# A change to a kernel

A Trainium2 kernel in raw Bass. Each change is traced through the code before it is run; then its result is given, and at the end why.

## The inputs

From the reference program:

~~~python
D_MODEL = 1024
BATCH = 1
SEQ = 512
DEPTH = 1
CHUNK = 64
CONV_CH = D_MODEL
CONV_WIDTH = 31
SG_WIDTH = D_MODEL
SG_HEADS = 8
SG_HEAD_DIM = SG_WIDTH // SG_HEADS
SG_BLOCK = 128
N_GROUPS = 4
EXPERTS_PER_GROUP = 8
N_EXPERTS = N_GROUPS * EXPERTS_PER_GROUP
TOP_K = 2
D_EXPERT = D_MODEL // 2
EXPERT_BLOCK = 256
IN_COLS = 2 * CONV_CH + 2 * SG_WIDTH + 2 * D_MODEL
EPS = 1e-6
N_HEADS_A = 8
HEAD_DIM_A = 64
N_IDX_HEADS = 16
IDX_DIM = 64
TOPK_MAX = 256
N_HEADS_B = 8
QK_NOPE_DIM = 64
QK_ROPE_DIM = 32
V_DIM_B = 64
Q_LORA = 384
KV_LORA = 256
D_MIX = N_HEADS_A * HEAD_DIM_A + N_HEADS_B * V_DIM_B
D_FF = 2816
ROPE_THETA = 10000.0
Q_BLOCK = 128
PROJ_SIZES = (
    N_HEADS_A * HEAD_DIM_A,
    HEAD_DIM_A,
    HEAD_DIM_A,
    N_IDX_HEADS * IDX_DIM,
    IDX_DIM,
    N_IDX_HEADS,
    Q_LORA,
    KV_LORA,
    QK_ROPE_DIM,
)
D_PROJ = sum(PROJ_SIZES)
_drawn_inputs = setup_inputs
def setup_inputs(seed=0):
    out = dict(first_inputs(seed))
    for name, value in second_inputs(seed + 1).items():
        if name != "x":
            out[name + "_2"] = value
    return out
def setup_inputs(seed=0):
    import zlib
    import numpy as np
    out = dict(_drawn_inputs(seed))
    spreads = {}
    factors = {'conv_ln_g': 2.897,
     'sg_ln_g': 3.708,
     'sg_ln_b': 3.307,
     'b_sg': 4.55,
     'b_router_group': 3.818,
     'b_router_expert': 4.312,
     'g_q_lat_2': 5.801,
     'g_kv_lat_2': 3.269,
     'g_ffn2_2': 3.158}
    for name, (base, spread) in spreads.items():
        noise = np.random.default_rng([zlib.crc32(name.encode()), seed]).standard_normal(out[name].shape)
        drawn = base * np.exp(spread * noise) if base else spread * noise
        out[name] = __import__('jax').numpy.asarray(drawn.astype(out[name].dtype))
    for name, factor in factors.items():
        out[name] = (out[name] * factor).astype(out[name].dtype)
    return out
~~~

## The kernel

This version passes the check below. Parts that the changes do not touch are left out, as marked.

~~~python
from contextlib import ExitStack
import numpy as np
import concourse.bass as bass
from concourse import mybir
P = 128
T = 512
TT = T // P
D = 1024
KT = D // P
EPS = 1e-6
CONV_W = 31
PAD = CONV_W - 1
# ... lines 13 to 21 left out
PASSES = (TOP * T) // CAP + EXPERTS
FF = 2816
FT = FF // P
HALF = D // 2
BIG = 1.0e5
NEG = -1.0e30
FAR = -3.0e38
MARK = -3.3e38
AWAY = 99.0
HA, HDA, HI, HB = 8, 64, 16, 8
NOPE, ROPE, VB = 64, 32, 64
# ... lines 33 to 38 stand in the diff
CK, CN = 2, 512
# ... lines 40 to 48 left out
C_WO, G_WO = 64, 16
C_UP = [72, 166]
G_UP = [18, 38]
N_UP = 11
C_DN = [116, 210]
G_DN = [29, 49]
C_MIX, G_MIX, N_MIX = 138, 31, 5
C_MO, G_MO = 158, 36
ROWS_G = (G_WO, G_DN[0], G_MO, G_DN[1])
TURNED = (19, 32, 39)
K_ID, K_ONE, K_UP, K_RA, K_RB = 0, 128, 256, 384, 512
K_CB = 640
K_IOTA = 1152
K_TOK = 1216
K_HALF = 1220
# ... lines 64 to 71 stand in the diff
    c[:, K_UP:K_UP + P] = p[:, None] < p[None, :]
    def rotation(starts, half):
        m = np.zeros((P, P), np.float32)
        for s in starts:
            for j in range(half):
                m[s + half + j, s + j] = -1
                m[s + j, s + half + j] = 1
        return m
# ... lines 80 to 87 left out
        return np.arange(T, dtype=np.float32)[None, :] * inv.astype(np.float32)[:, None]
    a = angles(HDA)[p % (HDA // 2)]
    c[:, K_CA:K_CA + T], c[:, K_SA:K_SA + T] = np.cos(a), np.sin(a)
    b = angles(ROPE)[p % (ROPE // 2)]
# ... lines 92 to 97 stand in the diff
        def sb(name, n, dt=F32):
            return ctx.enter_context(nc.sbuf_tensor(name, [P, n], dt))
        def sem(name):
            return ctx.enter_context(nc.semaphore(name))
        NR = GROUPS + EXPERTS
        const = sb("const", K_N)
# ... lines 104 to 120 left out
        whi_ = sb("w_hi", SPLIT * CK * CN, F32R)
        wlo_ = sb("w_lo", SPLIT * CK * CN, F32R)
        stat_mean = sb("stat_mean", T)
        stat_std = sb("stat_std", T)
        eps_col = eps_t[:, 0:1]
        sq_ = sb("sq", 2 * T)
        junk = sb("unused_squares", T)
        def tiles(t, n=T):
            return t[:, :].rearrange("p (k n) -> p k n", n=n)
        xT, sq = tiles(xT_), tiles(sq_)
        raw = raw_[:, :].rearrange("p (s k n) -> p s k n", s=RAW, k=CK)
        whi = whi_[:, :].rearrange("p (s k n) -> p s k n", s=SPLIT, k=CK)
        wlo = wlo_[:, :].rearrange("p (s k n) -> p s k n", s=SPLIT, k=CK)
# ... lines 134 to 157 left out
        with ExitStack() as c1:
            hhi_ = c1.enter_context(nc.sbuf_tensor("h_hi", [P, KT * T], F32R))
            hlo_ = c1.enter_context(nc.sbuf_tensor("h_lo", [P, KT * T], F32R))
            with nc.sbuf_tensor("arena1", [P, AR + 112], F32) as ar1:
                pass
            row_weight, small = ar1[:, AR:AR + PASSES + 4], ar1[:, AR + PASSES + 4:AR + 112]
            with ExitStack() as c2:
                ahi_ = c2.enter_context(nc.sbuf_tensor("act_hi", [P, FT * T], F32R))
                alo_ = c2.enter_context(nc.sbuf_tensor("act_lo", [P, FT * T], F32R))
                gated_ = c2.enter_context(nc.sbuf_tensor("gated", [P, 4 * T], F32))
            with ExitStack() as c3:
                c3.enter_context(nc.sbuf_tensor("branch_lead", [P, 8448], F32))
                shi_ = c3.enter_context(nc.sbuf_tensor("branch_hi", [P, KT * T], F32R))
                slo_ = c3.enter_context(nc.sbuf_tensor("branch_lo", [P, KT * T], F32R))
            with ExitStack() as c4:
# ... lines 173 to 179 stand in the diff
            pass
        hhi, hlo = tiles(hhi_), tiles(hlo_)
        ahi, alo = tiles(ahi_), tiles(alo_)
        shi, slo = tiles(shi_), tiles(slo_)
        ohi, olo = tiles(ohi_), tiles(olo_)
# ... lines 185 to 187 left out
        APW = PAD + T
# ... lines 189 to 217 left out
        psum = ctx.enter_context(nc.psum_tensor("psum", [P, 8, T], F32))
# ... lines 219 to 227 left out
        w_hi = sem("w_hi_ready")
        w_lo = sem("w_lo_ready")
        w_used = sem("w_used")
# ... lines 231 to 272 left out
        def group_read(eng, g):
            if g >= 0:
                eng.wait_ge(evac[g % 2], seen(g))
        chain = {"d": 0}
        def dlink(eng, ins):
            chain["d"] += 1
            ins.then_inc(dchain, 1)
            eng.wait_ge(dchain, chain["d"])
        cnt = dict.fromkeys(("sq_act", "sq_pe", "inverse"), 0)
        cnt["rsq"], cnt["rroot"], cnt["mean"] = 5 * TT, TT + 3, 3
        def square(eng, src, gain=1.0):
# ... lines 284 to 287 left out
        def squares(eng, src, tile_wait, n=KT, gain=None):
# ... lines 289 to 291 left out
        def sum_squares(eng, b, n=KT):
# ... lines 293 to 297 left out
        def root(eng, b, width=D):
# ... lines 299 to 309 left out
        def turn_half(eng, bt, half, ready=None):
# ... lines 311 to 353 left out
        def spread_read(eng, n, bt):
# ... lines 355 to 366 stand in the diff
                if k == spread_at:
                    spread(eng, n - 3, bt)
        def load_chunk(eng, c, slot, src, second=None, n2=0):
            if not isinstance(c, int) or c >= RAW:
                eng.wait_ge(w_lo, c - RAW + 1)
            if second is None:
                eng.dma_start(raw[:, slot, :, :], src).then_inc(w_raw[slot], 16)
# ... lines 374 to 401 stand in the diff
            mm.then_inc(w_used, 1)
        def mul_group(eng, c0, g, xh, xl, i=0, step=0):
# ... lines 404 to 487 left out
        def pool_block1(pool):
# ... lines 489 to 491 left out
            pool.wait_ge(sg_in, 48)
# ... lines 493 to 498 stand in the diff
            tiles_ = [(a, t) for t in range(TT) for a in range(CK)] if last else [(a, t) for a in range(CK) for t in range(TT)]
# ... lines 500 to 508 stand in the diff
        def pe_block1(pe):
# ... lines 510 to 627 left out
            for g in (G_WO, G_WO + 1):
                group_read(pe, g - 2)
# ... lines 630 to 636 stand in the diff
                        for q in range(4):
# ... lines 638 to 922 left out
        def residual_rows(dve, stage, half, used, scale=None, ts=range(TT)):
# ... lines 924 to 980 left out
        late = raw_[:, 2560:2560 + PASSES * EXPERTS].rearrange("p (n e) -> p n e", e=EXPERTS)
# ... lines 982 to 1375 left out
            pool.sem_inc(moe["done"], 1)
# ... lines 1377 to 1414 left out
        def pe_ffn(pe, j):
# ... lines 1416 to 1421 left out
            for half in range(2):
                g = G_DN[j] + half
# ... lines 1424 to 1430 stand in the diff
        def act_ffn(act, j):
# ... lines 1432 to 1482 left out
        def dve_ffn(dve, j):
# ... lines 1484 to 1557 left out
            for n in range(SPLIT, 2 * N_UP):
# ... lines 1559 to 1561 left out
                if n == N_UP + 3:
                    mean_of_first(dve, 8 * TT if j == 0 else 12 * TT)
# ... lines 1564 to 1580 stand in the diff
        w_uv = ar3[:, 11520:12544].rearrange("p (k n) -> p k n", k=2)
        kB = tiles(ar3[:, 12544:16640])
        vB = tiles(ar3[:, 16640:18688])
        qi = tiles(ar3[:, 18688:22784])
        qB = qi
# ... lines 1586 to 1626 stand in the diff
                slot = (C_MIX + k) % RAW
                sp.dma_start(raw[:, slot, :, dst:dst + n], wv[:, 2 * (k % 4):2 * (k % 4) + 2, src:src + n]).then_inc(s, 16)
            with nc.allow_non_contiguous_dma(reason="narrow columns"):
# ... lines 1630 to 1637 stand in the diff
                    load_chunk(sp, C_MIX + 4 * g + k, (C_MIX + k) % RAW, wv[:, 2 * k:2 * k + 2, c:c + CN])
            for k in range(12, 16):
                sp.wait_ge(w_lo, C_MIX + k - RAW + 1)
# ... lines 1641 to 1647 stand in the diff
                    sp.dma_start(part[:, k, :].rearrange("p (h f) -> p h f", f=NOPE),
                                 wkv[k][:, :, o:o + NOPE]).then_inc(mx["w_ukv_in"], 16)
            for k in range(4):
                load_chunk(sp, C_MIX + 16 + k, (C_MIX + k) % RAW, wv[:, 2 * k:2 * k + 2, C_QA:C_QA + CN])
# ... lines 1652 to 1668 stand in the diff
                lhs, rhs = qB[0:HQ, h, b * P:b * P + P], kB[0:HQ, h, 0:S]
# ... lines 1670 to 1677 left out
        def turn_p(pe, u):
# ... lines 1679 to 1683 left out
            for t in range(b + 1):
                mm = pe.transpose(psum[:, 2 + u % 2, t * P:t * P + P], p_buf[u % NP][:, t * P:t * P + P], ident)
# ... lines 1686 to 1693 stand in the diff
                    o = j * 64
                    lhs = vB[:, t, (h + j) * VB:(h + j + 1) * VB] if kind == "B" else kv_tok[:, t, 0:HDA]
                    mm = pe.matmul(psum[o:o + 64, 4 + h // 2, b * P:b * P + P], lhs, pT_buf[(u + j) % NT][:, t * P:t * P + P],
# ... lines 1697 to 1707 stand in the diff
                for t in range(TT):
                    mm = pe.transpose(psum[:, 7, t * P:t * P + P], mixb[:, KV, t * P:t * P + P], ident)
                mm.then_inc(mx["kv_t"], 1)
            def index_pair(p):
                q, b = idx_pairs[p]
# ... lines 1713 to 1721 stand in the diff
                    rows = slice(64 * j, 64 * j + 64)
# ... lines 1723 to 1729 stand in the diff
                    if k in (2, 4):
                        mm.then_inc(sq_u, 1)
            for c in range(4, 4 * N_MIX):
# ... lines 1733 to 1735 left out
                if c == 8:
# ... lines 1737 to 1754 stand in the diff
                if c == 17:
                    sum_latents()
            pe.wait_ge(mx["w_ukv_in"], 64)
            pe.wait_ge(mx["lat"], 5)
            for q in range(HB // 2):
# ... lines 1760 to 1791 stand in the diff
                elif u < len(units) and u % 2 == 0:
                    scores(pe, u)
                    scores(pe, u + 1)
                if 5 <= u < len(units) + 5:
# ... lines 1796 to 1814 stand in the diff
            square_half(act, 1, 1, (TT - 1,))
# ... lines 1816 to 1818 left out
            for k in range(3, 6):
# ... lines 1820 to 1826 stand in the diff
                    mx["kv_tok"], 1)
# ... lines 1828 to 1859 left out
            for h in range(HB):
                act.wait_ge(mx["k_nope"], h // 2 + 1)
                half = slice(h % 2 * NOPE, h % 2 * NOPE + NOPE)
                act.activation(kB[0:NOPE, h, :], psum[half, h // 2, :], ACT.Copy).then_inc(mx["k_nope_in"], 1)
# ... lines 1864 to 1872 stand in the diff
                act.activation(p_buf[u % NP][:, 0:P * (b + 1)], p_buf[u % NP][:, 0:P * (b + 1)], ACT.Exp,
# ... lines 1874 to 1879 left out
            def p_t(u):
                b = units[u][2]
                act.wait_ge(at_["p_t"], u + 1)
                if u >= NT:
# ... lines 1884 to 1893 stand in the diff
                if 1 <= u < len(units) + 1:
# ... lines 1895 to 1903 stand in the diff
                    square_half(act, 2, 0, range(TT))
# ... lines 1905 to 1922 stand in the diff
            def sine(r):
                kind = ropes[r][1]
                dve.wait_ge(mx["rot"], r + 1)
                if r >= 3:
                    dve.wait_ge(mx["rope"], r - 2)
# ... lines 1928 to 1942 stand in the diff
                        sine(r)
                    if r > rs[0]:
                        rotated(r - 1)
            def accumulate(q):
                if q == 0:
                    dve.wait_ge(mx["kv_tok"], 2)
                for j in range(2):
                    for i, b in enumerate((3, 2, 1)):
                        dve.wait_ge(mx["relu"], 3 * q + i + 1)
                        part, w = relu_of(q, b)[:, j, :], wi_tok[:, b, 2 * q + j:2 * q + j + 1]
                        if q == 0 and j == 0:
                            dve.tensor_scalar(sc[b], part, w, None, ALU.mult).then_inc(mx["acc"], 1)
                        else:
# ... lines 1956 to 1961 stand in the diff
# ... lines 1962 to 1966 left out
            for c in range(3, 20):
# ... lines 1968 to 1972 left out
# ... lines 1973 to 2023 stand in the diff
# ... lines 2024 to 2028 left out
                if u >= NP:
                    dve.wait_ge(at_["p_t"], u - NP + 1)
# ... lines 2031 to 2040 stand in the diff
                dve.reciprocal(p_inv[:, u % NP:u % NP + 1], p_sum[:, u % NP:u % NP + 1]).then_inc(at_["inverse"], 1)
            def divide(u):
# ... lines 2043 to 2049 stand in the diff
                if 2 <= u < len(units) + 2:
# ... lines 2051 to 2060 stand in the diff
                    residual_rows(dve, 2, 0, C_MO + 4)
# ... lines 2062 to 2066 left out
        def pool_mix(pool):
            pool.wait_ge(tables_in, 48)
            pool.wait_ge(w_used, C_MIX)
            for r in range(R_QA):
                group_read(pool, G_MIX + rot_group[r])
                if r >= 3:
                    pool.wait_ge(mx["rope"], r - 2)
                pool.tensor_tensor(cos_at(r), ropes[r][0], cos_of[ropes[r][1]], ALU.mult).then_inc(mx["cos"], 1)
# ... lines 2075 to 2088 stand in the diff
                p_u = p_buf[u % NP][:, 0:P * (b + 1)]
                pool.tensor_scalar(p_u, p_u, p_inv[:, u % NP:u % NP + 1], None, ALU.mult).then_inc(at_["p_pool"], 1)
# ... lines 2091 to 2179 left out
~~~

## The check

Each version is built for the chip and then run in the instruction-level simulator with its race detector on. The run must end, and the outputs must be finite and agree with the reference within bounds. A version can fail by a data race, a semaphore race, a deadlock, NaN or inf, wrong values, a read of memory that it has not written, or a refusal by the build. The simulator fills memory that was never written with NaN and refuses most reads of bytes that still belong to an earlier tile. The race detector takes semaphore waits and drains, with what follows from them, as order. Queue order serves between TensorE's matmuls and transposes, except in the row-tile case below; on another engine it does not order a compute instruction's write after an earlier compute instruction's read, whatever the distance. It also counts as data races, when nothing orders them, two engines on one PSUM bank and 32-partition quadrant, reads included; two matmuls from different row tiles of one tiling mode into one bank and quadrant; and two Pool instructions in which different Q7 cores both read or both write the same 16 partitions, the cores being counted from each operand's start partition. A wait on an engine's compute instruction covers its earlier compute instructions. Most reads of SBUF or PSUM bytes last written under another tensor's name are refused, padding included.

## Change 1, to the kernel above

~~~diff
--- before.py
+++ after.py
@@ -33,6 +33,7 @@
 QL, KVL = 384, 256
 C_QA, C_KA, C_VA, C_QI = 0, 512, 576, 640
 C_KI, C_WI, C_CQ, C_CKV, C_KR = 1664, 1728, 1744, 2128, 2384
+NARROW = 384
 TOPK = 128
 RAW, SPLIT = 4, 2
 WSLOTS = 3
@@ -64,8 +65,10 @@
 K_CA = 1224
 K_SA, K_CBT, K_SB = K_CA + T, K_CA + 2 * T, K_CA + 3 * T
 K_N = K_CA + 4 * T
+K_Q = K_N
+K_ALL = K_Q + P + 2 * T
 def constants():
-    c = np.zeros((P, K_N), np.float32)
+    c = np.zeros((P, K_ALL), np.float32)
     p = np.arange(P)
     c[:, K_ID:K_ID + P] = np.eye(P)
     c[:, K_ONE:K_ONE + P] = 1
@@ -92,6 +95,8 @@
     rope = ((p >= NOPE) & (p < NOPE + ROPE))[:, None]
     c[:, K_CBT:K_CBT + T] = np.where(rope, np.cos(b), 1)
     c[:, K_SB:K_SB + T] = np.where(rope, np.sin(b), 0)
+    c[:, K_Q:K_Q + P] = rotation(range(0, P, ROPE), ROPE // 2)
+    c[:, K_Q + P:K_Q + P + T], c[:, K_Q + P + T:K_ALL] = np.cos(b), np.sin(b)
     return c
 def program(nc, A, out):
     with ExitStack() as ctx:
@@ -173,7 +178,7 @@
                 c4.enter_context(nc.sbuf_tensor("attention_lead", [P, 8192], F32))
                 ohi_ = c4.enter_context(nc.sbuf_tensor("attention_hi", [P, KT * T], F32R))
                 c4.enter_context(nc.sbuf_tensor("attention_gap", [P, 256], F32))
-                olo_ = c4.enter_context(nc.sbuf_tensor("attention_lo", [P, KT * T], F32R))
+                olo_ = c4.enter_context(nc.sbuf_tensor("attention_lo", [P, KT * T // 2], F32R))
             with nc.sbuf_tensor("arena3", [P, AR], F32) as ar3:
                 pass
         with nc.sbuf_tensor("expert_input", [P, 2 * KT * T], F32) as hx_:
@@ -355,12 +360,12 @@
             eng.wait_ge(bc_r, n)
             eng.tensor_copy(stat_std[:, :], psum[:, bt, :]).then_inc(evac[(bt // 4) % 2], 1)
             eng.wait_ge(evac[(bt // 4) % 2], seen(TURNED[n - 1]) - 1)
-        def first_group(eng, c0, g, n, ready, spread_at):
+        def first_group(eng, c0, g, n, ready, spread_at, ms=range(4)):
             bt = 4 * ((g + 1) % 2)
             group_read(eng, g - 2)
             for k in range(4):
                 eng.wait_ge(lo_r, n * KT + max(2 if n == 4 else 4, 2 * k + 2))
-                mul_chunk(eng, c0, k, g, (2 * k, 2 * k + 1), hhi, hlo, k == 0, k == 3)
+                mul_chunk(eng, c0, k, g, (2 * k, 2 * k + 1), hhi, hlo, k == 0, k == 3, ms=ms)
                 if k == 0:
                     ready()
                     turn_half(eng, bt, 1)
@@ -374,28 +379,28 @@
             else:
                 eng.dma_start(raw[:, slot, :, 0:CN // 2], src).then_inc(w_raw[slot], 16)
                 eng.dma_start(raw[:, slot, :, CN // 2:CN], second).then_inc(w_raw2[slot], 16)
-        def split_hi(eng, c0, k, i=0, step=0, up=None):
+        def split_hi(eng, c0, k, i=0, step=0, up=None, n=CN):
             slot = (c0 + k) % RAW
             eng.wait_ge(w_raw[slot], 16 * ((c0 + k) // RAW + 1) + i * (16 * step // RAW))
             if up is not None:
                 eng.wait_ge(w_raw2[slot], 16 * (up // RAW + 1) + i * (16 * step // RAW))
             if step or c0 + k >= SPLIT:
                 eng.wait_ge(w_used, c0 + k - SPLIT + 1 + i * step)
-            eng.activation(whi[:, (c0 + k) % SPLIT, :, :], raw[:, slot, :, :], ACT.Copy).then_inc(w_hi, 1)
-        def split_lo(eng, c0, k, i=0, step=0):
+            eng.activation(whi[:, (c0 + k) % SPLIT, :, 0:n], raw[:, slot, :, 0:n], ACT.Copy).then_inc(w_hi, 1)
+        def split_lo(eng, c0, k, i=0, step=0, n=CN):
             slot, s = (c0 + k) % RAW, (c0 + k) % SPLIT
             eng.wait_ge(w_hi, c0 + k + 1 + i * step)
-            eng.tensor_tensor(wlo[:, s, :, :], raw[:, slot, :, :], whi[:, s, :, :].bitcast(F32),
+            eng.tensor_tensor(wlo[:, s, :, 0:n], raw[:, slot, :, 0:n], whi[:, s, :, 0:n].bitcast(F32),
                               ALU.subtract).then_inc(w_lo, 1)
         def mm3(eng, o, w_h, w_l, x_h, x_l, first, last):
             eng.matmul(o, w_h, x_h, start=first, stop=False)
             eng.matmul(o, w_h, x_l, start=False, stop=False)
             return eng.matmul(o, w_l, x_h, start=False, stop=last)
-        def mul_chunk(eng, c0, k, g, kts, xh, xl, first, last, i=0, step=0):
+        def mul_chunk(eng, c0, k, g, kts, xh, xl, first, last, i=0, step=0, ms=range(4)):
             s = (c0 + k) % SPLIT
             eng.wait_ge(w_lo, c0 + k + 1 + i * step)
             for a in range(CK):
-                for m in range(4):
+                for m in ms:
                     f = slice(m * P, m * P + P)
                     mm = mm3(eng, bank(g, m), whi[:, s, a, f], wlo[:, s, a, f], xh[:, kts[a], :], xl[:, kts[a], :],
                              first and a == 0, last and a == CK - 1)
@@ -493,6 +498,8 @@
             for t in range(TT):
                 pool.wait_ge(rn_r, t + 1)
                 pool.tensor_tensor(x_tok[:, t, :], x_tok[:, t, :], b_rows, ALU.add).then_inc(xb_r, 1)
+        def each(t, n=KT):
+            return [t[:, k, :] for k in range(n)]
         def mul_rows(eng, c, g, kts, xh, xl, first, last):
             s = c % SPLIT
             eng.wait_ge(w_lo, c + 1)
@@ -500,9 +507,9 @@
             for a, t in tiles_:
                 f = slice(t * P, t * P + P)
                 o, kt, end = bank(g, t), kts[a], last and a == CK - 1
-                eng.matmul(o, xh[:, kt, f], whi[:, s, a, :], start=(first and a == 0), stop=False)
-                eng.matmul(o, xl[:, kt, f], whi[:, s, a, :], start=False, stop=False)
-                mm = eng.matmul(o, xh[:, kt, f], wlo[:, s, a, :], start=False, stop=end)
+                eng.matmul(o, xh[kt][:, f], whi[:, s, a, :], start=(first and a == 0), stop=False)
+                eng.matmul(o, xl[kt][:, f], whi[:, s, a, :], start=False, stop=False)
+                mm = eng.matmul(o, xh[kt][:, f], wlo[:, s, a, :], start=False, stop=end)
                 if end and t < TT - 1:
                     mm.then_inc(row_done, 1)
             mm.then_inc(w_used, 1)
@@ -630,7 +637,7 @@
                 for k in range(4):
                     if g == G_WO:
                         pe.wait_ge(lo_r, 3 * KT + 2 * k + 2)
-                    mul_rows(pe, C_WO + 4 * (g - G_WO) + k, g, (2 * k, 2 * k + 1), hhi, hlo, k == 0, k == 3)
+                    mul_rows(pe, C_WO + 4 * (g - G_WO) + k, g, (2 * k, 2 * k + 1), each(hhi), each(hlo), k == 0, k == 3)
                     if g == G_WO + 1 and k == 1:
                         for t in range(TT):
                             x1_ready(pe, 0, t)
@@ -1424,7 +1431,8 @@
                 group_read(pe, g - 2)
                 for kp in range(N_UP):
                     pe.wait_ge(flo_r, N_UP * j + kp + 1)
-                    mul_rows(pe, C_DN[j] + N_UP * half + kp, g, (2 * kp, 2 * kp + 1), ahi, alo, kp == 0, kp == N_UP - 1)
+                    mul_rows(pe, C_DN[j] + N_UP * half + kp, g, (2 * kp, 2 * kp + 1), each(ahi, FT), each(alo, FT), kp == 0,
+                             kp == N_UP - 1)
                     if j == 0 and half == 1 and kp == 1:
                         group_read(pe, g - 1)
                         turn_half(pe, 4, 0)
@@ -1564,17 +1572,17 @@
                     if j == 0:
                         turned_low(dve, 5, 4, gain_of("g_mix_2"), range(4))
             if j == 0:
-                split_lo(dve, C_MIX, 0)
+                split_lo(dve, C_MIX, 0, n=NARROW)
                 residual_rows(dve, 1, 1, C_DN[0] + 2 * N_UP, 0.5)
         mx = {n: sem("mix_" + n) for n in (
             "w_uq_in", "w_ukv_in", "rot", "rot_read", "cos", "rope", "kv_t", "kv_tok", "idx", "relu", "acc",
-            "lat", "q", "q_raw", "q_rot", "q_rot_read", "q_cos", "q_rope", "k_nope", "k_nope_in", "k_pe", "v", "v_in",
+            "lat", "q", "q_raw", "q_nope", "q_nope_in", "q_rot", "q_rot_read", "q_cos", "q_rope", "q_in", "k_nope", "k_nope_in", "k_pe", "v", "v_in",
             "best", "marked", "hi", "lo")}
         at_ = {n: sem("att_" + n) for n in ("score", "max", "exp", "inverse", "p_pool", "p_act", "p_dve", "p_t", "p_t_in", "out")}
         kv_cols = [sem(f"mix_columns_in{k}") for k in range(4)]
         qa = tiles(ar3[:, 0:2048])
         mixb = tiles(ar3[:, 2048:6144])
-        KA, KI, KV, CKV, CQ = 0, 1, 2, 3, 5
+        KK, KV, CKV, CQ = 1, 2, 3, 5
         kz = tiles(ar3[:, 6144:8192])
         w_uq = ar3[:, 8192:10496].rearrange("p (k n) -> p k n", k=3)
         w_uk = ar3[:, 10496:11520].rearrange("p (k n) -> p k n", k=2)
@@ -1586,41 +1594,53 @@
         sc_at = {1: 22784, 2: 23040, 3: 23424}
         sc = {b: ar3[:, o:o + P * (b + 1)] for b, o in sc_at.items()}
         pr = tiles(ar3[:, 23936:25472])
-        p_buf = [pr[:, 0, :], pr[:, 1, :], pr[:, 2, :], mixb[:, KI, :]] + [mixb[:, CQ + k, :] for k in range(3)]
+        p_buf = [pr[:, 0, :], pr[:, 1, :], pr[:, 2, :], mixb[:, KK, :]] + [mixb[:, CQ + k, :] for k in range(3)]
         pT_buf = [sq[:, 0, :], sq[:, 1, :], mixb[:, CKV, :], mixb[:, CKV + 1, :]]
         NP, NT = len(p_buf), len(pT_buf)
         neg_max, p_sum, p_inv = (stat_mean[:, o:o + NP] for o in (32, 48, 64))
         wi_tok = ar3[:, 25472:25536].rearrange("p (t h) -> p t h", h=HI)
         kv_tok = ar3[:, 2048:2560].rearrange("p (t f) -> p t f", f=P)
         best = stat_mean[:, 0:24].rearrange("p (b e) -> p b e", e=8)
-        ropes = [(mixb[:, KI, :], "A", (2, 3)), (mixb[:, KA, :], "A", (0, 1)), (mixb[:, KV, :], "B", None)]
-        ropes += [(qi[:, k, :], "A", None) for k in range(8)] + [(qa[:, k, :], "A", None) for k in range(4)]
-        R_KI, R_KA, R_KV, R_QI, R_QA = 1, 2, 3, 3, 11
+        ropes = [(mixb[:, KK, :], "A"), (mixb[:, KV, :], "B")]
+        ropes += [(qi[:, k, :], "A") for k in range(8)] + [(qa[:, k, :], "A") for k in range(4)]
+        R_KV, R_QI, R_QA = 2, 2, 10
         rot_of = {"A": const[:, K_RA:K_RA + P], "B": const[:, K_RB:K_RB + P]}
         cos_of = {"A": const[:, K_CA:K_CA + T], "B": const[:, K_CBT:K_CBT + T]}
         sin_of = {"A": const[:, K_SA:K_SA + T], "B": const[:, K_SB:K_SB + T]}
         HQ = NOPE + ROPE
+        after_groups = hx_
+        q_rope = after_groups[:, 0:1024].rearrange("p (r n) -> p r n", n=T)
+        q_cos, q_sin = after_groups[:, 1024:1536], after_groups[:, 1536:2048]
+        q_turn = after_groups[:, 2048:2048 + P]
+        q_pr = after_groups[:, 2560:3584].rearrange("p (r n) -> p r n", n=T)
         def cos_at(r):
             return cosb[:, r % 3, :] if r < R_QA else ropes[r][0]
         pe_rows = slice(NOPE, HQ)
-        rot_bank = [4, 5, 6] + [0, 1, 2, 3] + [4, 5, 6, 7] + [0, 1, 2, 3]
-        rot_group = [0] * 3 + [1] * 4 + [2] * 4 + [4] * 4
+        rot_bank = [4, 5] + [0, 1, 2, 3] + [4, 5, 6, 7] + [4, 5, 6, 7]
+        rot_group = [0] * 2 + [1] * 4 + [2] * 4 + [4] * 4
         cosb = tiles(ar3[:, 17152:18688])
         lat_sq = [sq[:, 0, :], sq[:, 1, :]] + [cosb[:, k, :] for k in range(3)]
-        lat_root = [junk[:, :], stat_mean[:, :]]
+        lat_root = [junk[:, :], pr[:, 0, :]]
         relu_at = {3: 0, 2: 1024, 1: 1792}
         def relu_of(q, b):
             o = 12544 + 2304 * (q % 2) + relu_at[b]
             return ar3[:, o:o + 2 * P * (b + 1)].rearrange("p (j n) -> p j n", j=2)
         idx_pairs = [(q, b) for q in range(HI // 2) for b in (3, 2, 1)]
-        phase_of = [0] * 3 + [4] * 3 + [0] * 2
-        idx_after = {9: (0,), 10: (1, 2), 13: (3,), 14: (4, 5), 16: (6, 7)}
+        phase_of = [0] * 4 + [4] * 4
+        idx_after = {9: (0, 1), 10: (2, 3), 13: (4, 5), 14: (6, 7)}
         N_IDX = len(idx_pairs)
         units = [("B", 2 * q + j, b) for q in range(HB // 2) for b in range(TT) for j in range(2)]
         units += [("A", h, b) for b in range(TT) for h in range(HA)]
         NB = HB * TT
+        MO_K = (2, 3, 0, 1)
+        part_done = [8 * q + 8 for q in range(4)] + [NB + 8 * TT - 6 + 2 * q for q in range(4)]
+        part_at = {8 * q + 16: q for q in range(4)}
+        part_at.update({NB + 8 * TT + 3 + 2 * q: 4 + q for q in range(2)})
+        olo_k = each(olo, 4) + [hlo[:, 4 + k, :] for k in range(4)]
+        def out_tile(n):
+            return 4 + n if n < 4 else n - 4
         ROUNDS = TOPK // 8
-        EARLY, MID, LATE = 5, 4, 7
+        AMONG, STEPS, BEHIND = (15, 16, 17, 18, 19), 6, 42
         def sp_mix(sp):
             wv = A["w_in_2"].rearrange("o (k p) n -> p (o k) n", p=P)
             def cols(k, dst, src, n, s):
@@ -1630,8 +1650,8 @@
                 for k in range(4):
                     sp.wait_ge(w_lo, C_MIX + k - RAW + 1)
                     cols(k, 0, C_KA, 64, w_raw[(C_MIX + k) % RAW])
-                    for dst, src, n in ((64, C_KA, 64), (128, C_KI, 64), (192, C_KI, 64), (256, C_VA, 64),
-                                        (320, C_KR, ROPE), (352, C_WI, HI), (368, C_WI, HI), (384, C_CKV, P)):
+                    for dst, src, n in ((64, C_KI, 64), (128, C_VA, 64), (192, C_KR, ROPE), (224, C_WI, 2 * HI),
+                                        (256, C_CKV, P)):
                         cols(k, dst, src, n, kv_cols[k % 4])
             for g, c in ((1, C_QI), (2, C_QI + CN)):
                 for k in range(4):
@@ -1641,7 +1661,12 @@
                 cols(k, 0, C_CKV + P, P, w_raw[(C_MIX + k) % RAW])
                 cols(k, P, C_CQ, QL, kv_cols[k % 4])
             sp.wait_ge(w_used, C_MIX)
-            sp.dma_start(w_uq, A["w_uq_2"].rearrange("o (k p) n -> p (o k) n", p=P)).then_inc(mx["w_uq_in"], 16)
+            wuq = A["w_uq_2"].rearrange("o (k p) (h f) -> (o k) p h f", p=P, f=HQ)
+            for k in range(3):
+                sp.dma_start(w_uq[:, k, 0:HB * NOPE].rearrange("p (h f) -> p h f", f=NOPE),
+                             wuq[k][:, :, 0:NOPE]).then_inc(mx["w_uq_in"], 16)
+                sp.dma_start(w_uq[:, k, HB * NOPE:HB * HQ].rearrange("p (h f) -> p h f", f=ROPE),
+                             wuq[k][:, :, NOPE:HQ]).then_inc(mx["w_uq_in"], 16)
             wkv = A["w_ukv_2"].rearrange("o (k p) (h f) -> (o k) p h f", p=P, f=P)
             for k in range(2):
                 for part, o in ((w_uk, 0), (w_uv, NOPE)):
@@ -1652,17 +1677,23 @@
             wo = A["w_out_2"].rearrange("o (k p) n -> p (o k) n", p=P)
             for g in range(2):
                 for k in range(4):
-                    load_chunk(sp, C_MO + 4 * g + k, (C_MO + k) % RAW, wo[:, 2 * k:2 * k + 2, CN * g:CN * g + CN])
+                    load_chunk(sp, C_MO + 4 * g + k, (C_MO + k) % RAW,
+                               wo[:, 2 * MO_K[k]:2 * MO_K[k] + 2, CN * g:CN * g + CN])
+                    if g == 1 and k == 1:
+                        sp.wait_ge(w_used, C_MIX + 20)
+                        sp.dma_start(q_turn, A["consts"][:, K_Q:K_Q + P]).then_inc(mx["q_in"], 16)
+                        sp.dma_start(after_groups[:, 1024:2048], A["consts"][:, K_Q + P:K_ALL]).then_inc(mx["q_in"], 16)
         def scores(pe, u):
             kind, h, b = units[u]
             S = P * (b + 1)
             if u == 0:
                 pe.wait_ge(mx["v_in"], TT)
-                pe.wait_ge(mx["q_rot_read"], HB)
-                pe.wait_ge(mx["rot_read"], len(ropes))
+                pe.wait_ge(mx["q_nope_in"], HB)
                 pe.wait_ge(mx["k_pe"], HB)
             if kind == "B" and b == 0:
                 pe.wait_ge(mx["q_rope"], h + 1)
+            if u == NB:
+                pe.wait_ge(mx["rope"], len(ropes))
             if u >= 2:
                 pe.wait_ge(at_["max"], u - 1)
             if kind == "B":
@@ -1686,8 +1717,10 @@
             mm.then_inc(at_["p_t"], 1)
         def weigh(pe, u):
             kind, h, b = units[u]
-            if u == NB:
-                pe.wait_ge(mx["lo"], 1)
+            if kind == "A" and b == 0:
+                pe.wait_ge(mx["lo"], h // 2 + 1)
+            if u == 0:
+                pe.wait_ge(mx["q_rot_read"], 2)
             pe.wait_ge(at_["p_t_in"], u + 2)
             for t in range(b + 1):
                 for j in range(2):
@@ -1697,11 +1730,11 @@
                                    start=(t == 0), stop=(t == b))
             mm.then_inc(at_["out"], 2)
         def pe_mix(pe):
-            first_group(pe, C_MIX, G_MIX, 5, lambda: group_read(pe, G_DN[0] + 1), 2)
+            first_group(pe, C_MIX, G_MIX, 5, lambda: group_read(pe, G_DN[0] + 1), 2, range(3))
             def rotate_rows(rs):
                 group_read(pe, G_MIX + rot_group[rs[0]])
                 for r in rs:
-                    src, kind, _ = ropes[r]
+                    src, kind = ropes[r]
                     pe.matmul(psum[:, rot_bank[r], :], rot_of[kind], src, start=True, stop=True).then_inc(mx["rot"], 1)
             def turn_kv():
                 pe.wait_ge(mx["rope"], R_KV)
@@ -1713,9 +1746,7 @@
                 S = P * (b + 1)
                 if b == 3:
                     pe.wait_ge(mx["rope"], R_QI + q + 1)
-                    pe.wait_ge(mx["rot_read"], R_QI + (4 if q < 3 else 8))
-                    if q == 6:
-                        group_read(pe, G_MIX + 3)
+                    pe.wait_ge(mx["rot_read"], R_QI + (4 if q < 4 else 8))
                 if p >= 2:
                     pe.wait_ge(mx["relu"], p - 1)
                 for j in range(2):
@@ -1723,7 +1754,6 @@
                     pe.matmul(psum[:, phase_of[q] + 2 * (p % 2) + j, 0:S], qi[rows, q, b * P:b * P + P],
                               kz[rows, 2 + j, 0:S], start=True, stop=True).then_inc(mx["idx"], 1)
             def sum_latents():
-                pe.wait_ge(mx["relu"], N_IDX)
                 for k in range(5):
                     pe.wait_ge(sq_r, k + 1)
                     mm = pe.matmul(psum[:, k // 3, :], ones, lat_sq[k], start=(k in (0, 3)), stop=(k in (2, 4)))
@@ -1737,18 +1767,18 @@
                     pe.wait_ge(mx["rot_read"], R_KV)
                     pe.wait_ge(mx["kv_tok"], 2)
                 if c == 12:
-                    pe.wait_ge(mx["relu"], 9)
+                    pe.wait_ge(mx["relu"], 12)
                 if c == 16:
-                    pe.wait_ge(mx["relu"], 18)
+                    pe.wait_ge(mx["relu"], N_IDX)
                 mul_chunk(pe, C_MIX + 4 * (c // 4), k, g, (2 * k, 2 * k + 1), hhi, hlo, k == 0, k == 3)
                 if c == 4:
-                    rotate_rows(range(0, 3))
+                    rotate_rows(range(0, 2))
                 if c == 6:
                     turn_kv()
                 if c == 8:
-                    rotate_rows(range(3, 7))
+                    rotate_rows(range(2, 6))
                 if c == 12:
-                    rotate_rows(range(7, 11))
+                    rotate_rows(range(6, 10))
                 for q in idx_after.get(c, ()):
                     for p in range(3 * q, 3 * q + 3):
                         index_pair(p)
@@ -1760,32 +1790,30 @@
                 for k in range(2):
                     mm = pe.matmul(psum[:, q, :], w_uk[:, k, q * P:q * P + P], mixb[:, CKV + k, :], start=(k == 0), stop=(k == 1))
                 mm.then_inc(mx["k_nope"], 1)
+            rotate_rows(range(R_QA, len(ropes)))
             for t in range(TT):
                 pe.wait_ge(mx["k_nope_in"], 2 * t + 2)
                 for k in range(2):
                     mm = pe.matmul(psum[:, t, :], mixb[:, CKV + k, t * P:t * P + P], w_uv[:, k, :], start=(k == 0),
                                    stop=(k == 1))
                 mm.then_inc(mx["v"], 1)
-            pe.wait_ge(mx["w_uq_in"], 16)
-            group_read(pe, G_MIX + 4)
-            def rotate(h):
-                pe.wait_ge(mx["q_raw"], h + 1)
-                if h >= 2:
-                    pe.wait_ge(mx["q_rot_read"], h - 1)
-                pe.matmul(psum[0:HQ, 6 + h % 2, :], const[0:HQ, K_RB:K_RB + HQ], qB[0:HQ, h, :], start=True,
-                          stop=True).then_inc(mx["q_rot"], 1)
-            for h in range(HB):
-                if h >= 2:
-                    pe.wait_ge(mx["q_raw"], h - 1)
+            pe.wait_ge(mx["w_uq_in"], 96)
+            pe.wait_ge(mx["rot_read"], len(ropes))
+            for r in range(2):
                 for k in range(3):
-                    mm = pe.matmul(psum[0:HQ, 4 + h % 2, :], w_uq[:, k, h * HQ:h * HQ + HQ], mixb[:, CQ + k, :],
+                    mm = pe.matmul(psum[:, 4 + r, :], w_uq[:, k, HB * NOPE + P * r:HB * NOPE + P * r + P], mixb[:, CQ + k, :],
                                    start=(k == 0), stop=(k == 2))
                 mm.then_inc(mx["q"], 1)
-                if h:
-                    rotate(h - 1)
-            rotate(HB - 1)
             pe.wait_ge(mx["v_in"], TT)
-            rotate_rows(range(11, 15))
+            for q in range(HB // 2):
+                for k in range(3):
+                    mm = pe.matmul(psum[:, q, :], w_uq[:, k, q * P:q * P + P], mixb[:, CQ + k, :], start=(k == 0),
+                                   stop=(k == 2))
+                mm.then_inc(mx["q_nope"], 1)
+                if q < 2:
+                    pe.wait_ge(mx["q_raw"], q + 1)
+                    pe.wait_ge(mx["q_in"], 32)
+                    pe.matmul(psum[:, 6 + q, :], q_turn, q_rope[:, q, :], start=True, stop=True).then_inc(mx["q_rot"], 1)
             for u in range(len(units) + 6):
                 if u < NB:
                     scores(pe, u)
@@ -1796,19 +1824,21 @@
                     turn_p(pe, u - 5)
                 if u >= 7 and u % 2 == 1:
                     weigh(pe, u - 7)
-            pe.wait_ge(mx["lo"], 2)
             for half in range(2):
                 group_read(pe, G_MO + half - 2)
                 for k in range(4):
-                    mul_rows(pe, C_MO + 4 * half + k, G_MO + half, (2 * k, 2 * k + 1), ohi, olo, k == 0, k == 3)
+                    if half == 0:
+                        pe.wait_ge(mx["lo"], (4, 4, 6, 8)[k])
+                    kts = (2 * MO_K[k], 2 * MO_K[k] + 1)
+                    mul_rows(pe, C_MO + 4 * half + k, G_MO + half, kts, each(ohi), olo_k, k == 0, k == 3)
                     if half == 1 and k == 0:
                         group_read(pe, G_MO)
                         turn_half(pe, 0, 0)
         def act_mix(act):
             def mix_hi(k):
                 if k < 4 or 12 <= k < 16:
-                    act.wait_ge(kv_cols[k % 4], 16 * 8 if k < 4 else 16 * 9)
-                split_hi(act, C_MIX, k)
+                    act.wait_ge(kv_cols[k % 4], 16 * 5 if k < 4 else 16 * 6)
+                split_hi(act, C_MIX, k, n=NARROW if k < 4 else CN)
             mix_hi(0)
             square_half(act, 1, 1, range(TT - 1))
             mix_hi(1)
@@ -1820,7 +1850,6 @@
                 mix_hi(k)
             def rows_of_kv():
                 act.wait_ge(mx["kv_t"], 1)
-                act.wait_ge(mx["rope"], R_KA)
                 kv_ps = psum[:, 7, :].rearrange("p (t f) -> p t f", f=P)
                 act.activation(kv_tok, kv_ps, ACT.Copy).then_inc(mx["kv_tok"], 1)
                 act.activation(wi_tok, kv_ps[:, :, HQ:HQ + HI], ACT.Copy, scale=float(HI * 64) ** -0.5).then_inc(
@@ -1864,9 +1893,13 @@
             for t in range(TT):
                 act.wait_ge(mx["v"], t + 1)
                 act.activation(vB[:, t, :], psum[:, t, :], ACT.Copy).then_inc(mx["v_in"], 1)
+            for r in range(2):
+                act.wait_ge(mx["q"], r + 1)
+                act.activation(q_rope[:, r, :], psum[:, 4 + r, :], ACT.Copy).then_inc(mx["q_raw"], 1)
             for h in range(HB):
-                act.wait_ge(mx["q"], h + 1)
-                act.activation(qB[0:HQ, h, :], psum[0:HQ, 4 + h % 2, :], ACT.Copy).then_inc(mx["q_raw"], 1)
+                act.wait_ge(mx["q_nope"], h // 2 + 1)
+                half = slice(h % 2 * NOPE, h % 2 * NOPE + NOPE)
+                act.activation(qB[0:NOPE, h, :], psum[half, h // 2, :], ACT.Copy).then_inc(mx["q_nope_in"], 1)
             def exp(u):
                 b = units[u][2]
                 act.wait_ge(at_["max"], u + 1)
@@ -1884,10 +1917,9 @@
                     act.wait_ge(at_["out"], u - NT + 1)
                 act.activation(pT_buf[u % NT][:, 0:P * (b + 1)], psum[:, 2 + u % 2, 0:P * (b + 1)], ACT.Copy).then_inc(
                     at_["p_t_in"], 1)
-            def high(n, k):
-                act.wait_ge(at_["out"], n)
-                act.activation(ohi_[:, k * T:(k + 4) * T], psum[:, 4:8, :].rearrange("p b n -> p (b n)"),
-                               ACT.Copy).then_inc(mx["hi"], 1)
+            def high(n):
+                act.wait_ge(at_["out"], part_done[n])
+                act.activation(ohi[:, out_tile(n), :], psum[:, 4 + n % 4, :], ACT.Copy).then_inc(mx["hi"], 1)
             for u in range(len(units) + 5):
                 if u >= 5:
                     p_t(u - 5)
@@ -1895,9 +1927,10 @@
                     exp(u - 1)
                 if u % 2 == 0 and 4 <= u < NB + 4:
                     divide(u - 3)
-                if u == NB + 5:
-                    high(NB, 4)
-            high(len(units), 0)
+                if u in part_at:
+                    high(part_at[u])
+            high(6)
+            high(7)
             for k in range(SPLIT, 8):
                 split_hi(act, C_MO, k)
                 if k == 5:
@@ -1905,18 +1938,18 @@
                 if k == 6:
                     turned_high(act, 6, 0, gain_of("g_ffn2_2"), range(4))
         def dve_mix(dve):
-            dsts = [ar3[:, 2048:4096], ar3[:, 18688:20736], ar3[:, 20736:22784], ar3[:, 4096:6144], ar3[:, 0:2048]]
+            dsts = [ar3[:, 2560:4096], ar3[:, 18688:20736], ar3[:, 20736:22784], ar3[:, 4096:6144], ar3[:, 0:2048]]
             def read_group(g):
                 dve.wait_ge(w_used, C_MIX + 4 * g + 4)
-                b = 4 * ((G_MIX + g) % 2)
-                dve.tensor_tensor(tiles(dsts[g]), psum[:, b:b + 4, :],
-                                  stat_std[:, :].unsqueeze(1).to_broadcast([P, 4, T]), ALU.mult).then_inc(
+                b, n = 4 * ((G_MIX + g) % 2), 4 if g else NARROW // P
+                dve.tensor_tensor(tiles(dsts[g]), psum[:, b:b + n, :],
+                                  stat_std[:, :].unsqueeze(1).to_broadcast([P, n, T]), ALU.mult).then_inc(
                     evac[(G_MIX + g) % 2], 1)
-            split_lo(dve, C_MIX, 1)
+            split_lo(dve, C_MIX, 1, n=NARROW)
             invert_roots(dve, 2 * TT + 5, 2)
-            split_lo(dve, C_MIX, 2)
+            split_lo(dve, C_MIX, 2, n=NARROW)
             turned_low(dve, 5, 0, gain_of("g_mix_2"), range(4, KT))
-            split_lo(dve, C_MIX, 3)
+            split_lo(dve, C_MIX, 3, n=NARROW)
             spread_read(dve, 2, 0)
             split_lo(dve, C_MIX, 4)
             split_lo(dve, C_MIX, 5)
@@ -1928,15 +1961,16 @@
                 dve.tensor_tensor(pr[:, r % 3, :], psum[:, rot_bank[r], :], sin_of[kind], ALU.mult).then_inc(
                     mx["rot_read"], 1)
             def rotated(r):
-                src, kind, halves = ropes[r]
+                src = ropes[r][0]
                 dve.wait_ge(mx["rot_read"], r + 1)
                 dve.wait_ge(mx["cos"], r + 1)
-                if halves is None:
+                if r:
                     dve.tensor_tensor(src, cos_at(r), pr[:, r % 3, :], ALU.add).then_inc(mx["rope"], 1)
-                else:
-                    dve.tensor_tensor(kz[0:64, halves[0], :], cos_at(r)[0:64], pr[0:64, r % 3, :], ALU.add)
-                    dve.tensor_tensor(kz[64:P, halves[1], :], cos_at(r)[64:P], pr[64:P, r % 3, :], ALU.add).then_inc(
-                        mx["rope"], 1)
+                    return
+                for i in range(4):
+                    a, b = slice(64 * (i // 2), 64 * (i // 2) + 64), slice(64 * (i % 2), 64 * (i % 2) + 64)
+                    ins = dve.tensor_tensor(kz[b, i, :], cos_at(r)[a], pr[a, r % 3, :], ALU.add)
+                ins.then_inc(mx["rope"], 1)
             def rope(rs):
                 for r in range(rs[0], rs[-1] + 2):
                     if r <= rs[-1]:
@@ -1956,6 +1990,29 @@
                             dve.wait_ge(mx["acc"], 6 * q + 3 * j + i - 2)
                             dve.scalar_tensor_tensor(out=sc[b], in0=part, scalar=w, in1=sc[b], op0=ALU.mult,
                                                      op1=ALU.add).then_inc(mx["acc"], 1)
+            triangle = const[:, K_CB + 384:K_CB + 512]
+            def mask_corners():
+                dve.wait_ge(mx["acc"], 2 * N_IDX)
+                for b in (1, 2, 3):
+                    dlink(dve, dve.tensor_tensor(sc[b][:, b * P:b * P + P], sc[b][:, b * P:b * P + P], triangle, ALU.add))
+            def choose(i):
+                r, b = i // 6, i % 3 + 1
+                if i % 6 < 3:
+                    if r:
+                        dve.wait_ge(mx["marked"], 3 * r - 3 + b)
+                    dve.max(best[:, b - 1, :], sc[b]).then_inc(mx["best"], 1)
+                    return
+                dve.wait_ge(mx["best"], 3 * r + b)
+                dve.match_replace(sc[b], best[:, b - 1, :], sc[b], MARK).then_inc(mx["marked"], 1)
+                if r == ROUNDS - 1:
+                    dve.wait_ge(mx["marked"], 3 * r + b)
+                    dlink(dve, dve.tensor_scalar(sc[b], sc[b], MARK, NEG, ALU.not_equal, ALU.mult))
+            done = 0
+            def choose_to(n):
+                nonlocal done
+                while done < n:
+                    choose(done)
+                    done += 1
             def latents():
                 group_read(dve, G_MIX + 3)
                 for n, (name, first, k_n) in enumerate((("g_q_lat_2", CQ, 3), ("g_kv_lat_2", CKV, 2))):
@@ -1973,51 +2030,31 @@
                 if c % 4 == 3:
                     read_group(c // 4)
                 if c == 4:
-                    rope(range(0, 3))
+                    rope(range(0, 2))
                 if c == 8:
-                    rope(range(3, 7))
+                    rope(range(2, 6))
                 if c == 12:
-                    rope(range(7, 11))
+                    rope(range(6, 10))
                 for q in idx_after.get(c, ()):
                     accumulate(q)
                 if c == 17:
                     latents()
-            triangle = const[:, K_CB + 384:K_CB + 512]
-            dve.wait_ge(mx["acc"], 2 * N_IDX)
-            dve.wait_ge(mx["lat"], 5)
-            for b in (1, 2, 3):
-                dlink(dve, dve.tensor_tensor(sc[b][:, b * P:b * P + P], sc[b][:, b * P:b * P + P], triangle, ALU.add))
-            def choose(r):
-                for b in (1, 2, 3):
-                    dve.max(best[:, b - 1, :], sc[b]).then_inc(mx["best"], 1)
-                for b in (1, 2, 3):
-                    dve.wait_ge(mx["best"], 3 * r + b)
-                    dve.match_replace(sc[b], best[:, b - 1, :], sc[b], MARK).then_inc(mx["marked"], 1)
-                dve.wait_ge(mx["marked"], 3 * r + 3)
-                if r == ROUNDS - 1:
-                    for b in (1, 2, 3):
-                        dlink(dve, dve.tensor_scalar(sc[b], sc[b], MARK, NEG, ALU.not_equal, ALU.mult))
-            done = 0
-            def choose_to(n):
-                nonlocal done
-                while done < n:
-                    choose(done)
-                    done += 1
-            choose_to(EARLY)
-            for h in range(HB):
-                dve.wait_ge(mx["q_rot"], h + 1)
-                if h >= 3:
-                    dve.wait_ge(mx["q_rope"], h - 2)
-                dve.tensor_tensor(pr[pe_rows, h % 3, :], psum[pe_rows, 6 + h % 2, :], sin_of["B"][pe_rows],
-                                  ALU.mult).then_inc(mx["q_rot_read"], 1)
-                dve.wait_ge(mx["q_rot_read"], h + 1)
-                dve.wait_ge(mx["q_cos"], h + 1)
-                dve.tensor_tensor(qB[pe_rows, h, :], qB[pe_rows, h, :], pr[pe_rows, h % 3, :], ALU.add).then_inc(
-                    mx["q_rope"], 1)
-                choose_to(EARLY + (h + 1) * MID // HB)
-            rope(range(11, 15))
+                if c in AMONG:
+                    if c == AMONG[0]:
+                        mask_corners()
+                    choose_to(STEPS * (c - AMONG[0] + 1))
+            rope(range(R_QA, len(ropes)))
+            choose_to(BEHIND)
+            for r in range(2):
+                dve.wait_ge(mx["q_rot"], r + 1)
+                dve.tensor_tensor(q_pr[:, r, :], psum[:, 6 + r, :], q_sin, ALU.mult).then_inc(mx["q_rot_read"], 1)
+                choose_to(BEHIND + 3 * r + 3)
+                dve.wait_ge(mx["q_rot_read"], r + 1)
+                dve.wait_ge(mx["q_cos"], r + 1)
+                for h in range(4 * r, 4 * r + 4):
+                    j = slice(ROPE * (h % 4), ROPE * (h % 4) + ROPE)
+                    dve.tensor_tensor(qB[pe_rows, h, :], q_rope[j, r, :], q_pr[j, r, :], ALU.add).then_inc(mx["q_rope"], 1)
             dve.wait_ge(mx["rope"], len(ropes))
-            dve.wait_ge(mx["q_rope"], HB)
             def softmax_in(u):
                 kind, h, b = units[u]
                 S = P * (b + 1)
@@ -2031,10 +2068,9 @@
                 dve.tensor_tensor_reduce(out=p_buf[u % NP][:, 0:S], in0=psum[:, u % 2, 0:S], in1=bias, op0=ALU.add,
                                          op1=ALU.min, scale=-scale, scalar=-FAR,
                                          accum_out=neg_max[:, u % NP:u % NP + 1]).then_inc(at_["max"], 1)
-            def low(k, n):
-                dve.wait_ge(mx["hi"], n)
-                part = slice(k * T, (k + 4) * T)
-                dve.tensor_tensor(olo_[:, part], psum[:, 4:8, :].rearrange("p b n -> p (b n)"), ohi_[:, part].bitcast(F32),
+            def low(n):
+                dve.wait_ge(mx["hi"], n + 1)
+                dve.tensor_tensor(olo_k[out_tile(n)], psum[:, 4 + n % 4, :], ohi[:, out_tile(n), :].bitcast(F32),
                                   ALU.subtract).then_inc(mx["lo"], 1)
             def invert(u):
                 dve.wait_ge(at_["exp"], u + 1)
@@ -2043,7 +2079,7 @@
                 dve.wait_ge(at_["inverse"], u + 1)
                 part = p_buf[u % NP][:, 0:P * (units[u][2] + 1)]
                 dve.tensor_scalar(part, part, p_inv[:, u % NP:u % NP + 1], None, ALU.mult).then_inc(at_["p_dve"], 1)
-            choose_to(ROUNDS - LATE)
+            late = 6 * ROUNDS - BEHIND - 6
             for u in range(len(units) + 3):
                 if u < len(units):
                     softmax_in(u)
@@ -2051,10 +2087,11 @@
                     invert(u - 2)
                 if u % 2 == 0 and u >= NB + 4:
                     divide(u - 3)
-                choose_to(ROUNDS - LATE + LATE * min(u + 1, NB) // NB)
-                if u == NB + 5:
-                    low(4, 1)
-            low(0, 2)
+                choose_to(BEHIND + 6 + late * min(u + 1, NB) // NB)
+                if u - 1 in part_at:
+                    low(part_at[u - 1])
+            for n in range(5, 8):
+                low(n)
             for k in range(SPLIT, 8):
                 split_lo(dve, C_MO, k)
                 if k == 4:
@@ -2075,14 +2112,15 @@
             pool.wait_ge(mx["acc"], 2 * N_IDX)
             for h in range(HB):
                 pool.tensor_copy(kB[pe_rows, h, :], mixb[pe_rows, KV, :]).then_inc(mx["k_pe"], 1)
-            for h in range(HB):
-                pool.wait_ge(mx["q_rot"], h + 1)
-                pool.tensor_tensor(qB[pe_rows, h, :], qB[pe_rows, h, :], cos_of["B"][pe_rows], ALU.mult).then_inc(
-                    mx["q_cos"], 1)
-            pool.wait_ge(mx["q_cos"], HB)
+            pool.wait_ge(mx["k_pe"], HB)
             for r in range(R_QA, len(ropes)):
                 pool.wait_ge(mx["rot"], r + 1)
                 pool.tensor_tensor(cos_at(r), ropes[r][0], cos_of[ropes[r][1]], ALU.mult).then_inc(mx["cos"], 1)
+            pool.wait_ge(mx["cos"], len(ropes))
+            pool.wait_ge(mx["q_in"], 32)
+            for r in range(2):
+                pool.wait_ge(mx["q_rot"], r + 1)
+                pool.tensor_tensor(q_rope[:, r, :], q_rope[:, r, :], q_cos, ALU.mult).then_inc(mx["q_cos"], 1)
             for u in range(0, len(units), 2):
                 b = units[u][2]
                 pool.wait_ge(at_["inverse"], u + 1)
~~~

### Trace

1. Hunks in order.
- Constants: `NARROW = 384`; the table gains `K_Q` with a rotation and cos/sin, P + 2T columns.
- `attention_lo` is halved to 2048 columns.
- `first_group` and `mul_chunk` take `ms`; `split_hi`/`split_lo` take `n`; `mul_rows` takes lists of tiles.
- Semaphores `q_nope`, `q_nope_in`, `q_in` are added. KA and KI merge into `KK`; there are 14 ropes, with new banks and index order; `lat_root[1]` moves to `pr`.
- `q_rope`, `q_cos`, `q_sin`, `q_turn`, `q_pr` are placed in `hx_`.
- `MO_K`, `part_done`, `part_at`, `olo_k`, `out_tile`, `AMONG`, `STEPS`, `BEHIND` are added.
- sp: five narrow columns, split `w_uq` loads, `q_in` loads.
- PE, ACT, DVE, Pool: q projection split into nope and rope parts, choose in single steps, outputs in eight parts `high(n)`/`low(n)`.

2. Group 0 width. Does a fourth column block still get read? Columns are KA 0:64, KI 64:128, VA 128:192, KR 192:224, WI 224:256 (16 spare columns of CQ), CKV 256:384. `dsts[0]` is 2560:4096, three tiles 1 to 3, which are KK, KV and CKV. Five `cols` calls give `16 * 5`, and one more in chunks 12 to 15 gives `16 * 6`. Splits, `ms=range(3)` and `n = NARROW // P` agree at 384. Counts match.

3. Ropes. G_MIX = 31, so group 0 uses banks 4 to 6; `rot_bank` 4, 5 and `turn_kv` bank 7. Bank 7 was last read as group 29, which `group_read(eng, g - 2)` covers, or by `turned_low(dve, 5, 4, ...)` after it, which the `lo_r` wait in `first_group` covers. The four `kz` writes take i = 0..3: source halves 0, 0, 1, 1, destination halves 0, 1, 0, 1, in tiles 0..3; both inputs start on the same partition each time. `kv_tok` at 2048:2560 is mixb tile 0, free now.

4. Index pairs. q = 0..3 use banks 0 to 3 after c = 9, 10 (12 pairs, `relu` 12 before c = 12); q = 4..7 use banks 4 to 7 after c = 13, 14 (24 pairs, N_IDX before c = 16). `rot_read` is 2 + 4 and 2 + 8. `sum_latents` follows c = 16's wait, so its lost wait is replaced.

5. `lat_root[1] = pr[:, 0, :]`: can ACT overwrite what `rotated(9)` reads? Pair q = 7 waits `rope` 10 on PE, and the sums follow that, so ACT comes after. Rope 12 reuses slot 0, but its rotation follows PE's wait for `lat` 5. Closed.

6. `choose(i)`: i = 0..95, r = i // 6. Max of round r waits `marked` 3r - 3 + b, the replace waits `best` 3r + b; 30 steps among the chunks, then 42, 45, 48, and 96 at u = 31. The scores are finished before unit NB = 32.

7. `hx_` region. `expert_input` has 8192 columns, h_hi plus h_lo by their sizes and nesting. q buffers end at 3584, inside h_hi. The `q_in` loads wait `w_used` C_MIX + 20; ACT's `q_rope` write follows PE's `q`, issued after those matmuls. `w_uq_in` gets 3 × 2 × 16 = 96. `olo_k[4..7]` lies in hlo tiles 4 to 7, untouched by the q buffers.

8. B parts. `part_at` keys 16, 24, 32, 40 give n = 0..3 with `part_done` 8, 16, 24, 32. A units wait `lo` h // 2 + 1 before restarting bank 4 + h // 2. This half is consistent; after it `hi` = 4 and `lo` = 4.

9. A parts: do all four run? `part_at.update({NB + 8 * TT + 3 + 2 * q: 4 + q for q in range(2)})` with NB = 32 and TT = 4 gives 32 + 32 + 3 = 67 for n = 4 and 69 for n = 5. `units` has 64 entries. ACT's loop is `for u in range(len(units) + 5)`, u = 0..68: u = 67 runs `high(4)`, and 69 is never reached. After the loop come `high(6)` and `high(7)`. So `high(5)` is never issued; ACT issues seven increments of `hi`.

10. DVE's loop is `for u in range(len(units) + 3)`, u = 0..66, with `if u - 1 in part_at`. u - 1 reaches 65, so key 67 never matches and `low(4)` is never issued. Afterwards `for n in range(5, 8): low(n)`. `low(5)` waits `hi` 6: four B parts, `high(4)` makes 5, `high(6)` makes 6. That wait passes although part 5 was not written.

11. What does `low(5)` read? `ohi[:, out_tile(5), :]` is `ohi[:, 1, :]`. In `c4`, attention_hi starts at column 8192 of the arena, so tile 1 is columns 8704:9216. In `arena3` that is inside `w_uq = ar3[:, 8192:10496]`, filled by the `w_uq_in` loads under the arena3 name. `high` writes `ohi` tiles 4 to 7, 0, 2 and 3 only. The tile therefore still carries another tensor's bytes when DVE reads it.

12. Does anything stop earlier? `high(4)` needs `out` 58 and `high(6)` needs 62; both come from `weigh`, whose A waits need `lo` at most 4. All 64 units finish without parts 4 to 7, so ACT arrives. Later, `low(6)` waits `hi` 7 and passes; `low(7)` waits `hi` 8, which never comes, and PE's last `lo` 8 cannot come either. PE at k = 2 passes on `lo` 6 and would read olo tile 0, which `low(4)` never wrote; those bytes are kB's under arena3.

13. Weighing. The steps on ropes, choose and `hx_` close on printed waits. The missing `high(5)` and `low(4)` follow from loop bounds on every schedule. The hang at `hi` 8 is certain but lies behind `low(5)` on the DVE queue, and that instruction meets the refused read first. The forecast is a refused read of attention_hi tile 1, with the deadlock as the next fault should the read be let through.

Verdict before the run: it reads memory that it has not written, or goes out of bounds (chance of passing: 3 in 100).

### Result

The version read memory that it had not written, or went out of bounds.

~~~text
RuntimeError: Attempt to read data for sbuf tensor attention_hi (id: 41) accessed memory that's potentially conflicting with
  - arena3 (line 182, 
~~~

## Trying a fix

Steps 9 to 11 found it: keys 67 and 69 overrun the DVE and ACT loops, so `low(5)` reads attention_hi tile 1 while w_uq's arena3 bytes stand there. The message, cut after line 182, names both tensors. Keys 63 and 65, with a tail from part 6, fit both loops.

~~~diff
--- before.py
+++ after.py
@@ -1636,5 +1636,5 @@
         part_done = [8 * q + 8 for q in range(4)] + [NB + 8 * TT - 6 + 2 * q for q in range(4)]
         part_at = {8 * q + 16: q for q in range(4)}
-        part_at.update({NB + 8 * TT + 3 + 2 * q: 4 + q for q in range(2)})
+        part_at.update({NB + 8 * TT - 1 + 2 * q: 4 + q for q in range(2)})
         olo_k = each(olo, 4) + [hlo[:, 4 + k, :] for k in range(4)]
         def out_tile(n):
@@ -2091,5 +2091,5 @@
                 if u - 1 in part_at:
                     low(part_at[u - 1])
-            for n in range(5, 8):
+            for n in range(6, 8):
                 low(n)
             for k in range(SPLIT, 8):
~~~

ACT runs `high(4)` at u = 63 and `high(5)` at 65; DVE runs their lows at 64 and 66, then 6 and 7, so `hi` and `lo` both reach 8 in order. The earlier waits need `out` 58 and 60, hence `p_t_in` 58 and 60, which ACT gave by u = 62 and 64, so no circle forms. The remaining risk is the output projection, which the fault hid: it now reads the low halves from attention_lo and h_lo. Chance of passing: 84 in 100.

The patched version passed the check.

The run confirms that, with keys 63 and 65 and the tail `range(6, 8)`, all eight parts run, the output projection included; the patched version was not run on a chip. The patch cures the fault and gives up no printed overlap. Moving parts 4 and 5 behind both loops is another place to mend. The forecast's "so no circle forms" partly rested on left-out lines of `turn_p`, and the run bears it out. The two edits were tested only together.

## Why change 1 failed

A part issued from a loop needs, on each engine, a key that the loop's own test reaches or else a call after that engine's loop, and a count on `hi` does not show which part was written. Before the change, the B half ran at `u == NB + 5`, within both loops, and the A half ran as `high(len(units), 0)` and `low(0, 2)` after them.

A chip would be harmed too (not run): `low(7)` waits for `hi` 8 while only seven increments exist, so the DVE would hang there. The PE would hang at k = 2, where `mul_rows` waits for the `w_lo` of `split_lo(dve, C_MO, 2)`, which the DVE issues only after `low(7)`.

The trace in hindsight. The forecast was right, and steps 9 to 11 decided it. The message settles the refused read and its two tensors, though not the instruction; the hang of step 12 stays not run. One sentence of step 12 is false: PE at k = 2 passes `lo` 6 but would not read olo tile 0, because `mul_rows` first waits for `w_lo` C_MO + 3, and that split stands behind `low(7)` on the DVE. Step 3's "Bank 7 was last read as group 29" rests on left-out lines: the printed `turn_half(pe, 4, 0)`, issued after `group_read(pe, g - 1)`, may use banks from 4 later, and its body is left out. Step 13's "close on printed waits" therefore says too much about the ropes; step 5 also rests on left-out lines, since those in which ACT writes `lat_root` are not printed. The second faults, the missing `low(4)` and `hi` 8, are absent from the patched version: `low(4)` runs at u = 64 and eight `high` calls are issued.

To carry over. When work is keyed to trips of a software-pipelined loop, compare every key with the last trip of each engine's loop, including an offset test such as `u - 1 in part_at`, and check that the calls after the loop cover exactly the parts left.
